# A change to a kernel

A Trainium2 kernel in raw Bass. Each change is traced through the code before it is run; then its result is given, and at the end why.

## The inputs

From the reference program:

~~~python
D_MODEL = 1024
BATCH = 1
SEQ = 256
DEPTH = 1
GRID_W = 64
CTX_LEN = 256
N_MOD = 6
NORM_EPS = 1e-6
MIX_WIDTH = D_MODEL
RET_HEADS = 4
RET_WIDTH = MIX_WIDTH // 2
RET_DV = RET_WIDTH // RET_HEADS
RET_DK = RET_DV // 2
RET_CHUNK = 128
DIFF_HEADS = 4
DIFF_WIDTH = MIX_WIDTH - RET_WIDTH
DIFF_DV = DIFF_WIDTH // DIFF_HEADS
DIFF_D = DIFF_DV // 2
Q_BLOCK = 128
ROPE_DIM = RET_DK
ROPE_BASE = 10000.0
RET_QK_COLS = RET_HEADS * RET_DK
IN_SPLITS = (RET_QK_COLS, 2 * RET_QK_COLS, 2 * RET_QK_COLS + RET_WIDTH, 2 * RET_QK_COLS + 2 * RET_WIDTH, 2 * RET_QK_COLS + 2 * RET_WIDTH + DIFF_WIDTH, 2 * RET_QK_COLS + 2 * RET_WIDTH + 2 * DIFF_WIDTH)
IN_COLS = 2 * RET_QK_COLS + 2 * RET_WIDTH + 3 * DIFF_WIDTH
PEER_HEADS = 8
PEER_NKEYS = 128
PEER_N_EXPERTS = PEER_NKEYS * PEER_NKEYS
PEER_QDIM = 256
PEER_HALF = PEER_QDIM // 2
PEER_TOPK = 16
PEER_BLOCK = 128
D_PLE = 256
D_MIX = 2 * D_MODEL
GM_WIDTH = D_MIX // 2
GM_HEADS = 8
GM_HEAD_DIM = GM_WIDTH // GM_HEADS
def setup_inputs(seed=0):
    out = dict(first_inputs(seed))
    for name, value in second_inputs(seed + 1).items():
        if name != "x":
            out[name + "_2"] = value
    return out
def setup_inputs(seed=0):
    import zlib
    import numpy as np
    out = dict(_drawn_inputs(seed))
    spreads = {}
    factors = {'norm1_g': 8.0,
     'norm2_g': 8.0,
     'ret_norm_g': 8.0,
     'diff_qk_norm_g': 8.0,
     'diff_lambda': 5.666,
     'diff_norm_g': 31.422,
     'peer_w_query': 3.233,
     'peer_sub_keys': 3.243,
     'peer_u': 3.617,
     'peer_v': 3.233,
     'gm_ln_g_2': 91.11,
     'gm_ln_b_2': 200.0,
     'conv_b_2': 29.878,
     'ple_norm_2': 200.0,
     'ple_b_gate_2': 200.0,
     'ffn1_norm_2': 8.0,
     'mix_norm_2': 4.573,
     'gm_b_s_2': 28.2,
     'gm_out_norm_2': 8.0,
     'dt_bias_2': 3.046,
     'a_log_2': 4.511,
     'd_skip_2': 52.971,
     'ssm_norm_2': 8.0,
     'ffn2_norm_2': 8.0,
     'p_2': 2.884,
     'ple_w_gate_2': 4.152,
     'ple_w_proj_2': 2.893}
    for name, (base, spread) in spreads.items():
        noise = np.random.default_rng([zlib.crc32(name.encode()), seed]).standard_normal(out[name].shape)
        drawn = base * np.exp(spread * noise) if base else spread * noise
        out[name] = __import__('jax').numpy.asarray(drawn.astype(out[name].dtype))
    for name, factor in factors.items():
        out[name] = (out[name] * factor).astype(out[name].dtype)
    return out
~~~

## The kernel

This version passes the check below. Parts that the changes do not touch are left out, as marked.

~~~python
from contextlib import ExitStack
import numpy as np
import concourse.bass as bass
from concourse import mybir
F32 = mybir.dt.float32
F32R = mybir.dt.float32r
BF16 = mybir.dt.bfloat16
U32 = mybir.dt.uint32
ALU = mybir.AluOpType
ACT = mybir.ActivationFunctionType
AXX = mybir.AxisListType.X
MUL, ADD, SUB, MAX, MIN, EQ = ALU.mult, ALU.add, ALU.subtract, ALU.max, ALU.min, ALU.is_equal
EPS = 1e-6
LAM_INIT = 0.8 - 0.6 * 1.0
NEG = -3.0e38
CH = 2048
NRAW = 4
HF = CH // 2
NH = 3
AHEAD = 2
NQ = 4
QI = 128 // NQ
# ... lines 23 to 36 left out
class Queue:
    def __init__(self, sem, serial):
        self.sem, self.serial, self.n, self.ops, self.seen = sem, serial, 0, [], {}
    def last(self):
        return (self.sem, self.n)
    def do(self, fn, after=(), alone=False):
        waits = []
        own = [self.last()] if self.serial and self.n and not alone else []
        for s, v in own + [t for t in after if t is not None]:
            if self.seen.get(s.name, 0) < v:
                self.seen[s.name] = v
                waits.append((s, v))
        self.n += 1
        self.ops.append((waits, fn, self.sem, 1))
        return (self.sem, self.n)
    def dma(self, sem, fn, after=()):
        self.ops.append((list(after), fn, sem, 16))
# ... lines 54 to 58 left out
def bc(ap, axis, n):
    a = ap.unsqueeze(axis)
    shape = list(a.shape)
    shape[axis] = n
    return a.broadcast_to(shape)
def program(nc, wall, cols_d, rows_d, bigrows_d, dist_d, x_d, ctx_d, pT_d, gws_d, out_d, n_chunks):
    with ExitStack() as es:
        def sb(name, *shape, dt=F32):
            return es.enter_context(nc.sbuf_tensor(name, [128, *shape], dt))
        def sem(name):
            return es.enter_context(nc.semaphore(name))
        V, A, P, T = (Queue(sem("s_v"), True), Queue(sem("s_a"), True), Queue(sem("s_p"), True),
                      Queue(sem("s_t"), False))
        def tt(out, a, b, op, after=(), q=V):
            return q.do(lambda e: e.tensor_tensor(out, a, b, op), after)
        def ts(out, a, s1, s2=None, op0=MUL, op1=None, after=(), q=V):
            if op1 is None:
                return q.do(lambda e: e.tensor_scalar(out, a, s1, None, op0), after)
            return q.do(lambda e: e.tensor_scalar(out, a, s1, s2, op0, op1), after)
        def stt(out, a, s, b, op0=MUL, op1=ADD, after=()):
            return V.do(lambda e: e.scalar_tensor_tensor(out, a, s, b, op0, op1), after)
        def cp(out, a, after=(), q=V):
            return q.do(lambda e: e.tensor_copy(out, a), after)
        def red(out, a, op=ADD, after=()):
            return V.do(lambda e: e.tensor_reduce(out, a, AXX, op), after)
        def rcp(out, a, after=()):
            return V.do(lambda e: e.reciprocal(out, a), after)
        def mset(ap, c, after=(), q=P):
            return q.do(lambda e: e.memset(ap, c), after)
        def act(out, a, func, scale=1.0, bias=None, acc=None, after=()):
            if bias is None:
                if acc is None:
                    return A.do(lambda e: e.activation(out, a, func, scale=scale), after)
                return A.do(lambda e: e.activation(out, a, func, scale=scale, accum_out=acc), after)
            if acc is None:
                return A.do(lambda e: e.activation(out, a, func, bias=bias, scale=scale), after)
            return A.do(lambda e: e.activation(out, a, func, bias=bias, scale=scale, accum_out=acc), after)
        def pe(mms, after=()):
            def go(e):
                for o, l, r, st, sp in mms:
                    last = e.matmul(o, l, r, start=st, stop=sp, skip_group_check=True)
                return last
            return T.do(go, after)
        def petr(trs, after=()):
# ... lines 103 to 107 left out
        PB = [es.enter_context(nc.psum_tensor(f"pb{i}", [128, 512], F32)) for i in range(8)]
# ... lines 109 to 111 left out
        HX = sb("HX", 2, 8, 256, dt=F32R)
        HC = sb("HC", 2, 8, 256, dt=F32R)
# ... lines 114 to 116 left out
        modT = sb("modT", 48, 2)
# ... lines 118 to 120 left out
        def col(name):
            return cols[:, COFF[name][0]:COFF[name][1]]
        def row(name):
            return rows[:, ROFF[name][0]:ROFF[name][1]]
        ident = col("ident")
# ... lines 126 to 128 left out
            def get(self, *shape, dt=None):
                n = 1
                for s in shape:
                    n *= s
                v = ar[:, self.at:self.at + n]
                self.at += n
                assert self.at <= AW, self.at
                if dt is not None:
                    v = v.bitcast(dt)
                if len(shape) == 2:
                    v = v.rearrange("p (a b) -> p a b", a=shape[0])
                if len(shape) == 3:
                    v = v.rearrange("p (a b c) -> p a b c", a=shape[0], b=shape[1])
                return v
# ... lines 143 to 151 left out
        IN, XIN = (s_in, 32), (s_x, 32)
        class Stream:
            n = made = 0
            ready, freed = {}, {}
            lo = V
        def split_next():
# ... lines 158 to 160 left out
            src = raw[:, n % NRAW, (u % 2) * HF:(u % 2 + 1) * HF]
            land = (s_raw[n % NRAW], 16 * (n // NRAW + 1))
            old = Stream.freed.get(u - NH)
            ta = act(w_hi[:, u % NH, :], src, ACT.Copy, after=[land, old])
# ... lines 165 to 176 left out
        def mm3(out, l, r, start, stop):
            return [(out, l[0], r[0], start, False), (out, l[0], r[1], False, False),
                    (out, l[1], r[0], False, stop)]
        def hi_lo(hi, lo, full, after):
            ta = act(hi, full, ACT.Copy, after=after)
            return tt(lo, full, hi.bitcast(F32), SUB, after=list(after) + [ta])
        def barrier():
            ends = [q.last() for q in (V, A, P, T) if q.n]
            return ends
        a1 = Arena()
        ctx = a1.get(2, 1024)
        scr = a1.get(1024)
        xn = a1.get(4, 1024)
# ... lines 190 to 195 left out
        kTr = a2.get(2, 512)
# ... lines 197 to 205 left out
        def pj(i, a, b):
            if i < 2:
                return pjx[:, i, a:b]
            o = CTX_AT[a // 512]
            return pjc[:, i - 2, a + o:b + o]
        lg = sm[:, 0:8]
        sa, sb_, sc, sd = sm[:, 8:24], sm[:, 24:40], sm[:, 40:56], sm[:, 56:57]
        lam = sm[:, 57:58]
        dma_early = []
        def softplus_neg(out, a, t1, t2, t3, sign, n_after=()):
# ... lines 216 to 218 left out
            ta = act(t1, t1, ACT.Exp, scale=-1.0, after=[tv])
            ts(t2, t1, 1.0, op0=ADD, after=[ta])
            tv = V.last()
            ta = act(t3, t2, ACT.Ln, after=[tv])
# ... lines 223 to 234 left out
        for h in range(4):
# ... lines 236 to 240 left out
            ta = act(mtmp[:, 1, :], dist[:, 3, :], ACT.Exp, scale=lb)
# ... lines 242 to 245 left out
        tv = red(sa[:, 0:2], mtmp[:, 0, 0:128].rearrange("p (a b) -> p a b", a=2))
        ta = act(sa[:, 0:2], sa[:, 0:2], ACT.Exp, after=[tv])
        tt(lam, sa[:, 0:1], sa[:, 1:2], SUB, after=[ta])
        t_lam = ts(lam, lam, LAM_INIT, op0=ADD)
        c2 = col("c2")
        mfree = [None] * 4
        ta = act(c2, c2, ACT.Silu, after=[IN])
        c4 = HX[:, :, :, :].rearrange("p a k t -> p (a k t)")[:, 0:1024].rearrange("p (k m) -> p k m", k=8)
        tz = V.do(lambda e: e.memset(HX[:, :, :, :].bitcast(F32).rearrange("p a k t -> p (a k t)")[:, 0:1024], 0.0))
        c2v = c2.rearrange("p (k j) -> p k j", j=2)
        t_c = hi_lo(c4[:, :, 0:2], c4[:, :, 2:4], c2v, [ta, tz])
        for g in range(12):
            for hh in range(4):
                w, rdy, u = half()
                wv = view(w, "p (k n) -> p k n", k=2)
                mms = []
                for kk in range(2):
                    for part in range(2):
                        mms.append((PB[g % 4][:, :], c4[:, 2 * hh + kk, :], wv[part][:, kk, :],
                                    hh == 0 and kk == 0 and part == 0, hh == 3 and kk == 1 and part == 1))
                Stream.freed[u] = tp = pe(mms, [rdy, t_c, mfree[g % 4]])
            mfree[g % 4] = act(mrow[0:4, g, :], PB[g % 4][0:4, :], ACT.Copy, after=[tp])
        pm = PB[4][:, 0:192].rearrange("p (n j) -> p n j", j=4)
        tp = petr([(pm[:, n, :], mrow[0:4, n // 4, (n % 4) * 128:(n % 4 + 1) * 128], ident[0:4, 0:4])
                   for n in range(48)], [A.last(), IN])
        for j in range(2):
# ... lines 272 to 314 stand in the diff
        for j in range(2):
            ts(G1[:, :, j], modT[:, 8:16, j], 1.0, op0=ADD)
# ... lines 317 to 327 stand in the diff
        def heads8(ap):
            return ap.rearrange("p (h d) -> p h d", d=64)
        w5 = xn[:, 0:2, :].rearrange("p a b -> p (a b)")
        s1, s2 = w5[:, 0:512], w5[:, 512:1024]
        r8 = sa[:, 0:8]
        def qk_norm(ap, g, after):
            tt(s1, ap, ap, MUL, after=after)
            red(r8, heads8(s1))
            tv = ts(r8, r8, 1.0 / 64, EPS, MUL, ADD)
            ta = act(r8, r8, ACT.Sqrt, after=[tv])
            tt(heads8(ap), heads8(ap), bc(qkg[:, g * 64:(g + 1) * 64], 1, 8), MUL)
            rcp(r8, r8, after=[ta])
            return tt(heads8(ap), heads8(ap), bc(r8, 2, 64), MUL)
        def rope(ap, i, after):
            cs = col("cos").rearrange("p (t d) -> p t d", t=2)[:, i, :]
            sn = col("sin").rearrange("p (t d) -> p t d", t=2)[:, i, :]
            tt(heads8(s1), heads8(ap), bc(cs, 1, 8), MUL, after=after)
# ... lines 345 to 347 left out
            for b in range(2):
                for a in range(2):
                    o_, x_, s_ = tv[:, :, a, b, :], xv[:, :, a, 1 - b, :], bc(sv[:, a, b, :], 1, 8)
                    V.do(lambda e, o_=o_, x_=x_, s_=s_: e.tensor_tensor(o_, x_, s_, MUL), alone=True)
            return tt(ap, s1, s2, ADD)
        def side1():
# ... lines 354 to 370 left out
            def gather_T(z, dst, srcs):
                b = 6 + z
                tp = petr([(PB[b][:, j * 128:(j + 1) * 128], s_, ident) for j, s_ in enumerate(srcs)],
                          t_qk + [fr[z]])
                fr[z] = act(dst, PB[b][:, 0:128 * len(srcs)], ACT.Copy, after=[tp])
            for m in range(2):
                gather_T(0, qTr[:, m, :], [pj(i, m * 128, (m + 1) * 128) for i in range(2)])
                gather_T(1, kTr[:, m, :], [pj(i, 256 + m * 128, 256 + (m + 1) * 128) for i in range(4)])
                yield
            for m in range(4):
                gather_T(0, qTd[:, m, :], [pj(i, 1536 + m * 128, 1664 + m * 128) for i in range(2)])
                gather_T(1, kTd[:, m, :], [pj(i, 2048 + m * 128, 2176 + m * 128) for i in range(4)])
                yield
        steps = side1()
        Stream.lo = P
        for pos_, g in enumerate([3, 4, 0, 1, 5, 2]):
            tiles = [0, 1] if g in (2, 3) else [0, 1, 2, 3]
            for hh in range(4):
                w, rdy, u = half()
                wv = view(w, "p (k n) -> p k n", k=2)
                mms = []
                for i in tiles:
                    c0 = 256 if (g == 0 and i >= 2) else 0
                    b = PB[4 * (pos_ % 2) + i]
                    src = HX if i < 2 else HC
                    i0 = (i % 2) * 128
                    for kk in range(2):
# ... lines 398 to 404 stand in the diff
                c0 = 256 if (g == 0 and i >= 2) else 0
                o, b = pj(i, g * 512 + c0, (g + 1) * 512), PB[4 * (pos_ % 2) + i][:, c0:512]
                bankfree[(pos_ % 2, i)] = act(o, b, ACT.Silu if g == 2 else ACT.Copy, after=[tp])
            t_grp[g] = [A.last()]
        for _ in steps:
            pass
        Stream.lo = V
        t_pj = [V.last(), A.last()]
        t_qT = [A.last()]
        PT = xn[:, 0:2, :]
        yv = xn[:, 2:4, :]
        free_y = None
        t_pt = [None, None]
        used = [None, None]
        for h in range(4):
            base, m = 64 * (h % 2), h // 2
            for jj in range(2):
                b = PB[2 + jj]
                mms = []
                for j in (2 * jj, 2 * jj + 1):
                    mms.append((b[:, (j % 2) * 256:(j % 2) * 256 + 256],
                                kTr[base:base + 64, m, j * 128:(j + 1) * 128], qTr[base:base + 64, m, :], True, True))
                tp = pe(mms, t_qT + [t_pt[jj]])
                t_pt[jj] = stt(PT[:, h % 2, jj * 512:(jj + 1) * 512], b[:, :], 0.125,
                               msk[:, h, jj * 512:(jj + 1) * 512], MUL, MUL, after=[tp, used[h % 2], A.last()])
            mms = []
            for i in range(2):
                for j in range(4):
                    mms.append((PB[4 + i][:, h * 128:(h + 1) * 128],
                                PT[:, h % 2, j * 256 + i * 128:j * 256 + i * 128 + 128],
                                pj(j, 512 + h * 128, 512 + (h + 1) * 128), j == 0, j == 3))
            used[h % 2] = pe(mms, [V.last()] + t_pj)
        t_y = T.last()
        for i in range(2):
            t_yf = cp(yv[:, i, 0:512], PB[4 + i][:, :], after=[t_y])
        E = [[pj(0, 0, 512), pj(1, 0, 512)], [pj(0, 1536, 2048), pj(1, 1536, 2048)]]
# ... lines 441 to 446 stand in the diff
        s_free = [t_pt[0], t_pt[0], t_pt[0], t_pt[1]]
        def scores(n):
            h, i, r = n // 2, n % 2, n % 2
            return [pe([(PB[2 * r + p][:, :], qTd[64 * p:64 * p + 64, h, i * 128:(i + 1) * 128],
                         kTd[64 * p:64 * p + 64, h, :], True, True)], t_qT + [s_free[2 * r + p]]) for p in range(2)]
        def exps(n, tps):
            r = n % 2
            for p in range(2):
                b = PB[2 * r + p]
                m_ = mx[:, 2 * r + p:2 * r + p + 1]
                red(m_, b[:, :], MAX, after=[tps[p]])
                tv = ts(m_, m_, -0.125)
                s_free[2 * r + p] = t_e[r] = act(E[r][p], b[:, :], ACT.Exp, scale=0.125, bias=m_,
                                                 acc=sums[:, 2 * r + p:2 * r + p + 1], after=[tv, t_y])
        def combine(n):
            r = n % 2
            r_ = rr[:, 2 * r:2 * r + 2]
            rcp(r_, sums[:, 2 * r:2 * r + 2], after=[t_e[r]])
            ts(r_[:, 1:2], r_[:, 1:2], lam, -1.0, MUL, MUL)
            ts(aa[r], E[r][0], r_[:, 0:1], after=[aa_used[r]])
            return stt(aa[r], E[r][1], r_[:, 1:2], aa[r])
        def turn_a(n, tv):
            r = n % 2
            b = PB[4 + r]
            aa_used[r] = tp = petr([(b[:, j * 128:(j + 1) * 128], aa[r][:, j * 128:(j + 1) * 128], ident)
                                    for j in range(4)], [tv, tr_free[r]])
            tr_free[r] = act(aT[r], b[:, :], ACT.Copy, after=[tp, aT_used[r]])
        def weigh(n):
            h, i, r = n // 2, n % 2, n % 2
            aT_used[r] = pe([(PB[6 + i][:, h * 128:(h + 1) * 128], aT[r][:, j * 128:(j + 1) * 128],
                              pj(j, 2560 + h * 128, 2560 + (h + 1) * 128), j == 0, j == 3) for j in range(4)],
                            [tr_free[r]])
        for n in range(2):
            exps(n, scores(n))
        for n in range(8):
            tv = combine(n)
            if n < 6:
                tps = scores(n + 2)
            turn_a(n, tv)
            if n:
# ... lines 487 to 513 stand in the diff
                for i in range(2):
# ... lines 515 to 543 stand in the diff
        a5.at = 8192
        skeep = a5.get(2048)
        qT = a5.get(16, 256)
        S = a5.get(16, 128)
        assert a5.at <= 16384
        xn3 = qT.rearrange("p a b -> p (a b)")[:, 0:2048].rearrange("p (a b) -> p a b", a=2)
        scr3 = qT.rearrange("p a b -> p (a b)")[:, 2048:3072]
# ... lines 551 to 563 left out
        gate5 = a3.get(1024)
# ... lines 565 to 569 left out
        wfull = a3.get(512)
        WR = HC[:, :, :, :].rearrange("p a k t -> p (a k t)")[:, 0:2048].rearrange("p (r s n) -> p r s n", r=2, s=2)
        assert a6.at <= past_choice
        one32 = a3.get(2048)
        oneB = one32.bitcast(BF16).rearrange("p (a b c) -> p a b c", a=2, b=TB)
# ... lines 575 to 607 stand in the diff
            Stream.freed[u] = tt(skeep[:, m * HF:(m + 1) * HF], w[0].bitcast(F32), w[1].bitcast(F32), ADD,
                                 after=[rdy])
        sk = skeep.rearrange("p (m n) -> p m n", m=16)
        i16 = col("iota")[:, 0:16]
        Ss = [S, one32.rearrange("p (a b) -> p a b", a=16)]
        t_ss = []
        for i in range(2):
            for q4 in range(4):
                tp = pe([(PB[q4][:, j * 128:(j + 1) * 128], qT[:, 4 * q4 + j, i * 128:(i + 1) * 128],
                          sk[:, 4 * q4 + j, :], True, True) for j in range(4)], t_q + [V.last(), A.last()])
                t_s = act(Ss[i][:, 4 * q4:4 * q4 + 4, :].rearrange("p a b -> p (a b)"), PB[q4][:, :], ACT.Copy,
                          after=[tp])
            t_ss.append(t_s)
        def top16(jobs, after):
            for half_ in range(2):
                c_ = slice(8 * half_, 8 * half_ + 8)
                for n_, (vals, idx, src) in enumerate(jobs):
                    V.do(lambda e, v_=vals[:, c_], s_=src: e.max(v_, s_), after, alone=n_ > 0)
                for n_, (vals, idx, src) in enumerate(jobs):
                    V.do(lambda e, v_=vals[:, c_], s_=src, i_=idx[:, c_]: e.max_index(i_, v_, s_), alone=n_ > 0)
                if half_ == 0:
                    for n_, (vals, idx, src) in enumerate(jobs):
                        V.do(lambda e, v_=vals[:, c_], s_=src: e.match_replace(s_, v_, s_, NEG), alone=n_ > 0)
# ... lines 631 to 638 left out
        for i in range(2):
            Stream.lo = P
            for c in range(8 * i, 8 * i + 8):
                ps, tp = u_mm(c)
# ... lines 643 to 654 left out
            ta = act(gsel, gsel, ACT.Exp, after=[tv])
# ... lines 656 to 658 left out
            for side in range(2):
# ... lines 660 to 666 left out
                for h in range(8):
                    o_ = oh[:, h, :].rearrange("p (a b) -> p a b", a=16)
                    V.do(lambda e, o_=o_, h=h: e.tensor_tensor(o_, bc(paf[:, h, :], 2, 16), bc(i16, 1, 16), EQ),
                         alone=h > 0)
                for h in range(8):
                    o_ = oh[:, h, :].rearrange("p (a b) -> p a b", a=16)
                    V.do(lambda e, o_=o_, h=h, side=side: e.tensor_tensor(o_, o_, bc(ixf[:, 2 * h + side, :], 1, 16), MUL),
                         alone=h > 0)
# ... lines 675 to 678 left out
        for i, (src, rdy) in enumerate([(selC, sel0), (sel, sel_ready)]):
# ... lines 680 to 692 left out
        def one_hots(q, b):
# ... lines 694 to 697 left out
            tb_ = V.do(lambda e: e.tensor_tensor(oneB[:, r], bc(iota, 1, TB), bc(selT[:, 1, t0:t1], 2, 128), EQ),
                       alone=True)
# ... lines 700 to 703 left out
        def g_block(q, b, t_one, dst_free):
            r = b % 2
            mms = [(PB[6 + r][:, j * QI:(j + 1) * QI], oneB[:, r, j, :], oneA[:, r, k, j, :], k == 0, k == 2)
# ... lines 707 to 717 left out
        def make_w(c, src, t_src):
            q, i1 = c // 16, (2 * c) % QI
            wv = wfull.rearrange("p (i t) -> p i t", i=2)
# ... lines 721 to 723 left out
        def v_part(c, tw):
            for m in range(2):
                w, rdy, u = half()
                mms = []
# ... lines 728 to 733 left out
                Stream.freed[u] = afree[c % 2] = pe(mms, [rdy, tw])
        tw = make_w(0, act0[:, 0, :], t_act0)
        made = {0: one_hots(1, 0)}
        for c in range(64):
# ... lines 738 to 740 left out
            ps = None
            if 16 <= c + 1 < 64:
                ps, tu = u_mm(c + 1)
# ... lines 744 to 747 left out
            if c < 63:
                if ps is None:
                    tw = make_w(c + 1, act0[:, c + 1, :], t_act0)
                else:
                    ufree[(c + 1) % 2] = act(actb[:, (c + 1) % 2, :], ps, ACT.Gelu,
                                             after=[tu, wdone.get(c - 1)])
                    tw = make_w(c + 1, actb[:, (c + 1) % 2, :], ufree[(c + 1) % 2])
        tp = T.last()
        for i in range(2):
# ... lines 757 to 765 stand in the diff
            sg = a.get(2, 512)
            mfull = a.get(512)
# ... lines 768 to 775 stand in the diff
            bfree = [None, None]
            def gu(c):
# ... lines 778 to 784 stand in the diff
                        tv = tt(mfull, sg[:, c % 2, :], PB[b][:, :], MUL, after=[ta, tp])
                        bfree[c % 2] = hi_lo(mid[:, c % 2, 0, :], mid[:, c % 2, 1, :], mfull, [tv, dfree[c % 2]])
                return bfree[c % 2]
            def down(c, tm):
                for m in range(2):
                    w, rdy, u = half()
                    mms = []
                    for i in range(2):
                        a_ = m * 256 + i * 128
                        for hf in range(2):
                            mms += mm3(PB[2 * i + hf][:, :], [mid[:, c % 2, s_, a_:a_ + 128] for s_ in range(2)],
                                       [v_[:, hf * 512:(hf + 1) * 512] for v_ in w], c == 0 and m == 0,
                                       c == 10 and m == 1)
                    Stream.freed[u] = dfree[c % 2] = pe(mms, [rdy, tm])
            tm = gu(0)
            for c in range(11):
                nx = gu(c + 1) if c < 10 else None
                down(c, tm)
                tm = nx
# ... lines 804 to 810 stand in the diff
        u = a.get(2, 1024)
        v = a.get(2, 1024)
        z = a.get(2, 1024)
        xbT = a.get(12, 260)
        cvT = a.get(12, 256)
        big = a.get(2048)
        gw = a.get(8, 128)
        xs = a.get(2, 1024)
# ... lines 819 to 831 left out
        xn_ = xs
        scr_ = y[:, 0, :]
        lnst = a.get(16)
        tmp = a.get(3, 32)
        BIG = (s_big, 16)
# ... lines 837 to 844 stand in the diff
        t_gw = P.do(lambda e: e.affine_select(out=gw, in_=gw, pattern=[[0, 8], [1, 128]], compare_op=ALU.is_ge,
                                              fill=0.0, base=0, channel_multiplier=-1), [(s_gw, 16)])
        dtw = col("dtw").rearrange("p (k n) -> p k n", k=8)
        dtp = HC[:, :, :, :].rearrange("p a k t -> p (a k t)")[:, 0:256].rearrange("p (s k n) -> p s k n", s=2, k=8)
        t_dw = hi_lo(dtp[:, 0], dtp[:, 1], dtw, bar)
# ... lines 850 to 856 stand in the diff
                mms += mm3(PB[6][:, i * 16:(i + 1) * 16], hl(k, i), [dtp[:, s_, k, :] for s_ in range(2)],
                           k == 0, k == 7)
        t_dt = pe(mms, t_h + [t_dw])
        t_ev = {}
        def side():
            for i in range(2):
                tt(dt[:, i, :], PB[6][:, i * 16:(i + 1) * 16], row("dtb"), ADD, after=[t_dt])
            dtf = dt.rearrange("p a b -> p (a b)")
            softplus_neg(tmp[:, 0, :], dtf, tmp[:, 1, :], tmp[:, 2, :], dta.rearrange("p a b -> p (a b)"), 1)
            cp(dtf, tmp[:, 0, :])
            ta = act(an, row("alog"), ACT.Exp)
            ts(an, an, -1.0, after=[ta])
            t_dta = tt(dta, dt, bc(an, 1, 2), MUL)
            tp = pe([(PB[7][:, i * 16:(i + 1) * 16], col("tri"), dta[:, i, :], True, True) for i in range(2)], [t_dta])
            yield
            cw = col("convw").rearrange("p (m k) -> p m k", k=4)
            cb_ = col("convb")
            for m in range(12):
                tv = ts(cvT[:, m, :], xbT[:, m, 4:260], cw[:, m, 3:4], cb_[:, m:m + 1], MUL, ADD, after=[t_zero])
                for k in range(3):
                    tv = stt(cvT[:, m, :], xbT[:, m, 1 + k:257 + k], cw[:, m, k:k + 1], cvT[:, m, :])
                t_cv = act(cvT[:, m, :], cvT[:, m, :], ACT.Silu, after=[tv])
                if m == 0:
                    tv = cp(acs, PB[7][:, 0:32].rearrange("p (a b) -> p a b", a=2), after=[tp])
# ... lines 881 to 886 left out
            free = {4: None, 5: None}
# ... lines 888 to 911 left out
            for i in range(2):
                tv = ts(v[:, i, :], v[:, i, :], lnst[:, i:i + 1], op0=SUB)
                ta = act(y[:, i, :], v[:, i, :], ACT.Square, acc=lnst[:, 2 + i:3 + i], after=[tv])
            yield
            tv = ts(lnst[:, 2:4], lnst[:, 2:4], 1.0 / 1024, EPS, MUL, ADD, after=[ta])
            ta = act(lnst[:, 2:4], lnst[:, 2:4], ACT.Sqrt, after=[tv])
# ... lines 918 to 938 left out
            for h in range(16):
# ... lines 940 to 949 left out
                if h % 8 == 7:
                    s_ = slice(g_ * 512, (g_ + 1) * 512)
# ... lines 952 to 965 left out
        steps = side()
        gfree_ = [None, None]
        for gi, (name, dst, f) in enumerate([("v", v, ACT.Gelu), ("v", v, ACT.Gelu), ("u", u, ACT.Gelu),
                                             ("u", u, ACT.Gelu), ("z", z, ACT.Silu), ("z", z, ACT.Silu)]):
            b0 = 2 * (gi % 2)
            for hh in range(4):
                w, rdy, uu = half()
                wv = view(w, "p (k n) -> p k n", k=2)
                mms = []
# ... lines 975 to 987 left out
        for _ in steps:
            pass
        Stream.lo = V
        for i in range(2):
            tt(y[:, i, :], y[:, i, :], z[:, i, :], MUL, after=[t_ev["z"]])
        tp = T.last()
        sq = xdt
        for i in range(2):
            act(sq[:, i, :], u[:, i, :], ACT.Square, acc=lnst[:, 4 + i:5 + i], after=[V.last(), tp])
            for g_ in range(2):
                act(sq[:, i, g_ * 512:(g_ + 1) * 512], y[:, i, g_ * 512:(g_ + 1) * 512], ACT.Square,
                    acc=lnst[:, 6 + 2 * i + g_:7 + 2 * i + g_])
        ts(lnst[:, 4:6], lnst[:, 4:6], 1.0 / 1024, EPS, MUL, ADD, after=[A.last()])
        tv = ts(lnst[:, 6:10], lnst[:, 6:10], 1.0 / 512, EPS, MUL, ADD)
        ta = act(lnst[:, 4:10], lnst[:, 4:10], ACT.Sqrt, after=[tv])
        rcp(lnst[:, 4:10], lnst[:, 4:10], after=[ta])
        for i in range(2):
            ts(u[:, i, :], u[:, i, :], lnst[:, 4 + i:5 + i])
            for g_ in range(2):
                s_ = slice(g_ * 512, (g_ + 1) * 512)
                ts(y[:, i, s_], y[:, i, s_], lnst[:, 6 + 2 * i + g_:7 + 2 * i + g_])
        catg = col("catg")
        cat = [HX, HC]
        def out_cat(k0):
            def go(k, ps, tp):
# ... lines 1013 to 1027 stand in the diff
        xn_ = a.get(2, 1024)
        scr_ = a.get(1024)
        gt = a.get(2, 1024)
        big2 = a.get(2048)
        pT = a.get(2, 256)
# ... lines 1033 to 1041 stand in the diff
                tt(gt[:, i, s_], PB[2 * i + hf][:, :], big2[:, s_], ADD, after=[tp, (s_big, 32)])
        act(gt, gt, ACT.Sigmoid, after=[V.last()])
        pf = pT.rearrange("p a b -> p (a b)")
        pr = HC[:, :, :, :].rearrange("p a k t -> p (a k t)")[:, 0:1024].rearrange("p (s k t) -> p s k t", s=2, k=2)
# ... lines 1046 to 1052 stand in the diff
                tt(gt[:, i, s_], gt[:, i, s_], PB[4 + 2 * i + hf][:, :], MUL, after=[tp, A.last()])
            tt(x[:, i, :], x[:, i, :], gt[:, i, :], ADD)
        for i in range(2):
            act(scr_, x[:, i, :], ACT.Square, acc=rs[:, i:i + 1], after=[V.last()])
        tv = ts(rs[:, 0:2], rs[:, 0:2], 1.0 / 1024, EPS, MUL, ADD, after=[A.last()])
        ta = act(rs[:, 0:2], rs[:, 0:2], ACT.Sqrt, after=[tv])
        rcp(rs[:, 0:2], rs[:, 0:2], after=[ta])
        for i in range(2):
            stt(gt[:, i, :], x[:, i, :], rs[:, i:i + 1], big2[:, 1024:2048], MUL, MUL)
        P.dma(s_out, lambda e: e.dma_start(out_d.rearrange("(i p) d -> p i d", p=128), gt), [V.last()])
        assert Stream.n == 2 * n_chunks, Stream.n
        block = es.enter_context(nc.Block())
        @block.sync
        def _(e):
# ... lines 1067 to 1069 left out
            for n in range(n_chunks):
                if n == 2:
                    e.dma_start(x[:, :, :], x_d.rearrange("(i p) d -> p i d", p=128)).then_inc(s_x, 16)
                    e.dma_start(ctx, ctx_d.rearrange("(i p) d -> p i d", p=128)).then_inc(s_x, 16)
                if n >= NRAW:
                    for s_, v_ in released[n - NRAW]:
                        e.wait_ge(s_, v_)
                e.dma_start(raw[:, n % NRAW, :], wall[n]).then_inc(s_raw[n % NRAW], 16)
        @block.tensor
        def _(e):
            T.run(e)
        @block.scalar
        def _(e):
            A.run(e)
        @block.vector
        def _(e):
            V.run(e)
        @block.gpsimd
        def _(e):
# ... lines 1089 to 1168 left out
~~~

## The check

Each version is built for the chip and then run in the instruction-level simulator with its race detector on. The run must end, and the outputs must be finite and agree with the reference within bounds. A version can fail by a data race, a semaphore race, a deadlock, NaN or inf, wrong values, a read of memory that it has not written, or a refusal by the build. The simulator fills memory that was never written with NaN and refuses most reads of bytes that still belong to an earlier tile.

## Change 1, to the kernel above

~~~diff
--- before.py
+++ after.py
@@ -272,43 +272,48 @@
             tt(modT[:, :, j], pm[:, :, j], col("bmod"), ADD, after=[tp])
             t_mod = tt(modT[:, :, j], modT[:, :, j], pm[:, :, 2 + j], ADD)
         rs = sm[:, 58:62]
-        def norm_T(srcs, after, gcols, scols, xn_, scr_, nf=1024, outs=None):
+        def norm_T(srcs, each, after, xn_, scr_, outs, nf=1024):
             nt = len(srcs)
             for i, s in enumerate(srcs):
-                ta = act(scr_, s, ACT.Square, acc=rs[:, i:i + 1], after=after)
+                ta = act(scr_, s, ACT.Square, acc=rs[:, i:i + 1], after=list(after) + [each[i]])
             tv = ts(rs[:, 0:nt], rs[:, 0:nt], 1.0 / nf, EPS, MUL, ADD, after=[ta])
             ta = act(rs[:, 0:nt], rs[:, 0:nt], ACT.Sqrt, after=[tv])
-            rcp(rs[:, 0:nt], rs[:, 0:nt], after=[ta])
+            tv = rcp(rs[:, 0:nt], rs[:, 0:nt], after=[ta])
+            t_xn = []
             for i, s in enumerate(srcs):
-                tv = ts(xn_[:, i, :], s, rs[:, i:i + 1])
-            turn(lambda i, k: xn_[:, i, k * 128:(k + 1) * 128], nt, 8, gcols, scols, outs, [tv])
-        def turn(src, nt, nk, gcols, scols, outs, after):
-            free = {}
-            for k in range(nk):
-                b = 4 + k % 4
+                if i % 2:
+                    t_xn.append(act(xn_[:, i, :], s, ACT.Copy, scale=rs[:, i:i + 1], after=[tv]))
+                else:
+                    t_xn.append(ts(xn_[:, i, :], s, rs[:, i:i + 1], after=after))
+            return turn(lambda i, k: xn_[:, i, k * 128:(k + 1) * 128], nt, range(8), outs, t_xn, banks=(5, 6, 7))
+        def turn(src, nt, ks, outs, after, banks=(4, 5, 6, 7)):
+            free, toks, pend = {}, [], []
+            for n, k in enumerate(ks):
+                b = banks[n % len(banks)]
                 tp = petr([(PB[b][:, i * 128:(i + 1) * 128], src(i, k), ident) for i in range(nt)],
                           list(after) + [free.get(b)])
                 w = 128 * nt
-                free[b] = outs(k, PB[b][:, 0:w], tp)
-        fsc = sb("fsc", 2, 256)
+                free[b], rest = outs(k, PB[b][:, 0:w], tp)
+                if pend:
+                    toks.append(pend.pop()())
+                pend.append(rest)
+            return toks + [pend.pop()()]
+        fsc = sb("fsc", 3, 256)
         class Fs:
             n = 0
-            used = [None, None]
         def split_out(ps, hi, lo, gain, shift, after):
-            r = Fs.n % 2
+            f = fsc[:, Fs.n % 3, :]
             Fs.n += 1
-            f = fsc[:, r, :]
             if shift is None:
                 tf = ts(f, ps, gain, after=after)
-            elif r:
-                tf = act(f, ps, ACT.Identity, scale=gain, bias=shift, after=list(after) + [Fs.used[r]])
             else:
                 tf = ts(f, ps, gain, shift, MUL, ADD, after=after)
-            Fs.used[r] = hi_lo(hi, lo, f, [tf])
-            return Fs.used[r]
-        def evac_h(gc, scx):
+            ta = act(hi, f, ACT.Copy, after=[tf])
+            return tf, lambda: V.do(lambda e: e.tensor_tensor(lo, f, hi.bitcast(F32), SUB), [tf, ta], alone=True)
+        def evac_h(gc, scx, after=()):
             def go(k, ps, tp):
-                return split_out(ps, HX[:, 0, k, :], HX[:, 1, k, :], gc(k), scx(k) if scx else None, [tp])
+                return split_out(ps, HX[:, 0, k, :], HX[:, 1, k, :], gc(k), scx(k) if scx else None,
+                                 [tp] + list(after))
             return go
         G1 = sc[:, 0:16].rearrange("p (k j) -> p k j", j=2)
         G2 = sa[:, 0:8]
@@ -317,11 +322,11 @@
             tt(G1[:, :, j], G1[:, :, j], col("n1"), MUL)
         t_g1 = V.last()
         def out1(k, ps, tp):
-            split_out(ps[:, 0:256], HX[:, 0, k, :], HX[:, 1, k, :], G1[:, k, 0:1], modT[:, k, 0:1],
-                      [tp, t_g1, t_mod])
+            _, fin = split_out(ps[:, 0:256], HX[:, 0, k, :], HX[:, 1, k, :], G1[:, k, 0:1], modT[:, k, 0:1],
+                               [tp, t_g1, t_mod])
+            fin()
             return split_out(ps[:, 256:512], HC[:, 0, k, :], HC[:, 1, k, :], G1[:, k, 1:2], modT[:, k, 1:2], [tp])
-        norm_T([x[:, 0, :], x[:, 1, :], ctx[:, 0, :], ctx[:, 1, :]], [XIN], None, None, xn, scr, outs=out1)
-        t_h = [V.last(), A.last()]
+        t_hk = norm_T([x[:, 0, :], x[:, 1, :], ctx[:, 0, :], ctx[:, 1, :]], [XIN] * 4, [], xn, scr, out1)
         bankfree = {}
         t_grp = {}
         qkg = row("qkg")
@@ -398,7 +403,8 @@
                         k = 2 * hh + kk
                         mms += mm3(b[:, c0:512], [src[:, s_, k, i0:i0 + 128] for s_ in range(2)],
                                    [v_[:, kk, c0:512] for v_ in wv], k == 0, k == 7)
-                Stream.freed[u] = tp = pe(mms, [rdy] + t_h + [bankfree.get((pos_ % 2, i)) for i in tiles])
+                Stream.freed[u] = tp = pe(mms, [rdy, t_hk[2 * hh + 1]] +
+                                          [bankfree.get((pos_ % 2, i)) for i in tiles])
                 if pos_:
                     next(steps, None)
             for i in tiles:
@@ -441,6 +447,12 @@
         aa = [pj(0, 2048, 2560), pj(1, 2048, 2560)]
         aT = [pj(2, 2048, 2560), pj(3, 2048, 2560)]
         mx, sums, rr = sa[:, 0:4], sa[:, 4:8], sa[:, 8:12]
+        r16 = sb_[:, 0:16]
+        ysq = kTr
+        mg = col("mixg")
+        t_mg = ts(mg[:, 4:8], mg[:, 4:8], 1.0 - LAM_INIT)
+        def heads4(ap):
+            return ap.rearrange("p (h d) -> p h d", d=128)
         t_e = [None, None]
         aa_used, aT_used, tr_free = [None, None], [None, None], [t_yf, t_yf]
         e_free = [None, None]
@@ -487,27 +499,38 @@
                 weigh(n - 1)
             if n < 6:
                 exps(n + 2, tps)
+            if n in (2, 3):
+                y_ = yv[:, n - 2, 0:512]
+                tt(ysq[:, n - 2, :], y_, y_, MUL, after=[t_y])
+                red(r16[:, 4 * n - 8:4 * n - 4], heads4(ysq[:, n - 2, :]))
+            if n == 6:
+                tv = ts(r16[:, 0:8], r16[:, 0:8], 1.0 / 128, EPS, MUL, ADD)
+                ta = act(r16[:, 0:8], r16[:, 0:8], ACT.Sqrt, after=[tv])
+                rcp(r16[:, 0:8], r16[:, 0:8], after=[ta])
+                for i in range(2):
+                    yh = heads4(yv[:, i, 0:512])
+                    tt(yh, yh, bc(r16[:, 4 * i:4 * i + 4], 2, 128), MUL)
+                    t_ret = tt(yv[:, i, 0:512], yv[:, i, 0:512], pj(i, 1024, 1536), MUL)
         weigh(7)
-        for i in range(2):
-            cp(yv[:, i, 512:1024], PB[6 + i][:, :], after=[T.last()])
-        ysq = pj(0, 0, 1024)
-        r16 = sa[:, 0:16]
-        for i in range(2):
-            tt(ysq, yv[:, i, :], yv[:, i, :], MUL)
-            red(r16[:, 8 * i:8 * i + 8], ysq.rearrange("p (h d) -> p h d", d=128))
-        tv = ts(r16, r16, 1.0 / 128, EPS, MUL, ADD)
-        ta = act(r16, r16, ACT.Sqrt, after=[tv])
-        rcp(r16, r16, after=[ta])
-        for i in range(2):
-            yh = yv[:, i, :].rearrange("p (h d) -> p h d", d=128)
-            tt(yh, yh, bc(r16[:, 8 * i:8 * i + 8], 2, 128), MUL)
-            tt(yv[:, i, 0:512], yv[:, i, 0:512], pj(i, 1024, 1536), MUL)
-        mg = col("mixg")
-        ts(mg[:, 4:8], mg[:, 4:8], 1.0 - LAM_INIT)
-        t_yn = [V.last(), T.last()]
-        turn(lambda i, k: yv[:, i, k * 128:(k + 1) * 128], 2, 8, None, None, evac_h(lambda k: mg[:, k:k + 1], None), t_yn)
-        t_h = [V.last(), A.last()]
-        def tok_major(nk, banks, lhs, after, per=2, first=True, last=True):
+        t_av = [aT_used[0], aT_used[1]]
+        t_cp = [act(yv[:, i, 512:1024], PB[6 + i][:, :], ACT.Copy, after=t_av) for i in range(2)]
+        def y_block(i, k):
+            return yv[:, i, k * 128:(k + 1) * 128]
+        out3 = evac_h(lambda k: mg[:, k:k + 1], None, [t_mg])
+        t_hk = turn(y_block, 2, range(4), out3, [t_ret] + tr_free, banks=(4, 5))
+        for i in range(2):
+            y_ = yv[:, i, 512:1024]
+            tt(ysq[:, i, :], y_, y_, MUL, after=[t_cp[i]])
+            red(r16[:, 8 + 4 * i:12 + 4 * i], heads4(ysq[:, i, :]))
+        tv = ts(r16[:, 8:16], r16[:, 8:16], 1.0 / 128, EPS, MUL, ADD)
+        ta = act(r16[:, 8:16], r16[:, 8:16], ACT.Sqrt, after=[tv])
+        rcp(r16[:, 8:16], r16[:, 8:16], after=[ta])
+        for i in range(2):
+            yh = heads4(yv[:, i, 512:1024])
+            tv = tt(yh, yh, bc(r16[:, 8 + 4 * i:12 + 4 * i], 2, 128), MUL)
+        t_hk += turn(y_block, 2, range(4, 8), out3, [tv] + t_hk + t_cp, banks=(6, 7, 4, 5))
+        t_s = list(s_free)
+        def tok_major(nk, banks, lhs, t_k, after=(), steps=None):
             for k in range(nk):
                 w, rdy, u = half()
                 mms = []
@@ -515,29 +538,38 @@
                     for hf in range(2):
                         mms += mm3(PB[banks[2 * i + hf]][:, :], lhs(k, i), [v_[:, hf * 512:(hf + 1) * 512] for v_ in w],
                                    k == 0, k == nk - 1)
-                Stream.freed[u] = pe(mms, [rdy] + list(after))
+                Stream.freed[u] = pe(mms, [rdy, t_k[k]] + list(after))
+                if steps is not None:
+                    for _ in range(2):
+                        next(steps, None)
             return T.last()
         def hl(k, i):
             return [HX[:, s_, k, i * 128:(i + 1) * 128] for s_ in range(2)]
-        def row_of(colap, dst, dg, banks):
+        def row_of(colap, dst, dg, banks, after):
+            used_ = [None, None]
             for k in range(8):
-                tv = ts(dg[:, k % 2, :], ident, colap(k), after=[T.last()])
-                tp = pe([(PB[banks[k // 4]][:, (k % 4) * 128:(k % 4 + 1) * 128], ones, dg[:, k % 2, :], True, True)],
-                        [tv, t_ones, A.last()])
+                tv = ts(dg[:, k % 2, :], ident, colap(k), after=[used_[k % 2]])
+                yield
+                used_[k % 2] = tp = pe([(PB[banks[k // 4]][:, (k % 4) * 128:(k % 4 + 1) * 128], ones, dg[:, k % 2, :],
+                                         True, True)], [tv] + after)
             for b in range(2):
                 cp(dst[:, b * 512:(b + 1) * 512], PB[banks[b]][:, :], after=[tp])
         gate = pjx[:, 0, 2048:3072]
         ones = pj(0, 1024, 1152)
         dg = pj(1, 1152, 1408).rearrange("p (a b) -> p a b", a=2)
-        t_ones = mset(ones, 1.0, after=t_yn)
-        row_of(lambda k: modT[:, 16 + k, 0:1], gate, dg, [4, 5])
-        tp = tok_major(8, [0, 1, 2, 3], hl, t_h)
+        t_ones = mset(ones, 1.0, after=[t_ret])
+        steps = row_of(lambda k: modT[:, 16 + k, 0:1], gate, dg, [4, 5], [t_ones] + t_hk)
+        tp = tok_major(8, [0, 1, 2, 3], hl, t_hk, t_s, steps)
+        for _ in steps:
+            pass
         yo = pj(1, 0, 512)
+        t_x = []
         for i in range(2):
             for hf in range(2):
                 tt(yo, PB[2 * i + hf][:, :], gate[:, hf * 512:(hf + 1) * 512], MUL, after=[tp])
-                tt(x[:, i, hf * 512:(hf + 1) * 512], x[:, i, hf * 512:(hf + 1) * 512], yo, ADD)
-        bar = barrier()
+                tv = tt(x[:, i, hf * 512:(hf + 1) * 512], x[:, i, hf * 512:(hf + 1) * 512], yo, ADD)
+            t_x.append(tv)
+        bar = [A.last(), P.last(), T.last()]
         a3 = Arena()
         G = a3.get(2, 256, QI)
         a5 = Arena()
@@ -575,33 +607,44 @@
         ts(G2, modT[:, 32:40, 0], 1.0, op0=ADD, after=bar)
         tt(G2, G2, col("n2"), MUL)
         t_g2 = V.last()
-        out2 = evac_h(lambda k: G2[:, k:k + 1], lambda k: modT[:, 24 + k, 0:1])
-        norm_T([x[:, 0, :], x[:, 1, :]], bar + [t_g2], None, None, xn3, scr3, outs=out2)
-        t_h = [V.last(), A.last()]
+        out2 = evac_h(lambda k: G2[:, k:k + 1], lambda k: modT[:, 24 + k, 0:1], [t_g2])
+        t_hk = norm_T([x[:, 0, :], x[:, 1, :]], t_x, bar, xn3, scr3, out2)
+        t_h = t_hk
         ones = G[:, 0, 0:4, :].rearrange("p a b -> p (a b)")
         dg = G[:, 0, 8:16, :].rearrange("p a b -> p (a b)").rearrange("p (a b) -> p a b", a=2)
-        t_ones = mset(ones, 1.0, after=bar)
-        row_of(lambda k: modT[:, 40 + k, 0:1], gate5, dg, [4, 5])
-        t_row = [V.last()]
-        def feat_major(nchunks, dst, after, banks, evac):
+        t_ones = mset(ones, 1.0, after=bar + [t_x[1]])
+        steps = row_of(lambda k: modT[:, 40 + k, 0:1], gate5, dg, [4, 5], [t_ones] + t_h)
+        def feat_major(nchunks, t_k, banks, evac, steps=None):
             free = {}
             for c in range(nchunks):
                 b = banks[c % len(banks)]
                 for m in range(2):
-                    tp = feat_half(PB[b][:, m * 256:(m + 1) * 256], list(after) + [free.get(b)])
+                    tp = feat_half(PB[b][:, m * 256:(m + 1) * 256], [free.get(b)], t_k if c == m == 0 else None)
                 free[b] = evac(c, PB[b][:, :], tp)
-        def feat_half(out, after):
+                if steps is not None:
+                    for _ in range(2):
+                        next(steps, None)
+        def feat_half(out, after, t_k=None):
             w, rdy, u = half()
             wv = view(w, "p (k n) -> p k n", k=8)
             mms = []
             for k in range(8):
-                mms += mm3(out, [v_[:, k, :] for v_ in wv], [HX[:, s_, k, :] for s_ in range(2)], k == 0, k == 7)
-            Stream.freed[u] = tp = pe(mms, [rdy] + list(after))
+                m_ = mm3(out, [v_[:, k, :] for v_ in wv], [HX[:, s_, k, :] for s_ in range(2)], k == 0, k == 7)
+                if t_k is None:
+                    mms += m_
+                else:
+                    tp = pe(m_, [rdy, t_k[k]] + list(after))
+            if t_k is None:
+                tp = pe(mms, [rdy] + list(after))
+            Stream.freed[u] = tp
             return tp
         def ev_q(c, ps, tp):
             o = qT[:, 2 * c:2 * c + 2, :].rearrange("p a b -> p (a b)")
             return act(o, ps, ACT.Copy, after=[tp]) if c % 2 else cp(o, ps, after=[tp])
-        feat_major(8, None, t_h + t_row, [6, 7], ev_q)
+        feat_major(8, t_h, [2, 3], ev_q, steps)
+        for _ in steps:
+            pass
+        t_row = [V.last()]
         t_q = [V.last(), A.last()]
         for m in range(2):
             w, rdy, u = half()
@@ -757,9 +800,9 @@
             for hf in range(2):
                 yo = actb[:, 0, :]
                 tt(yo, PB[2 * i + hf][:, :], gate5[:, hf * 512:(hf + 1) * 512], MUL, after=[tp])
-                tt(x[:, i, hf * 512:(hf + 1) * 512], x[:, i, hf * 512:(hf + 1) * 512], yo, ADD)
+                t_x[i] = tt(x[:, i, hf * 512:(hf + 1) * 512], x[:, i, hf * 512:(hf + 1) * 512], yo, ADD)
         def ffn(gname):
-            bar = barrier()
+            bar = [A.last(), P.last(), T.last()]
             a = Arena()
             xn_ = a.get(2, 1024)
             scr_ = a.get(1024)
@@ -768,8 +811,7 @@
             mid = HC[:, :, :, :].rearrange("p a k t -> p (a k t)")[:, 0:2048].rearrange(
                 "p (r s n) -> p r s n", r=2, s=2)
             g = col(gname)
-            norm_T([x[:, 0, :], x[:, 1, :]], bar, None, None, xn_, scr_, outs=evac_h(lambda k: g[:, k:k + 1], None))
-            t_h = [V.last(), A.last()]
+            t_k = norm_T([x[:, 0, :], x[:, 1, :]], t_x, bar, xn_, scr_, evac_h(lambda k: g[:, k:k + 1], None))
             gfree_, ufree_, dfree = None, None, [None, None]
             prev = None
             bk = [(4, 5), (6, 7)]
@@ -778,7 +820,8 @@
                 for part in range(2):
                     b = bk[c % 2][part]
                     for m in range(2):
-                        tp = feat_half(PB[b][:, m * 256:(m + 1) * 256], t_h + [bfree[c % 2]])
+                        tp = feat_half(PB[b][:, m * 256:(m + 1) * 256], [bfree[c % 2]] if c > 1 else t_k[-4:],
+                                       t_k if c == part == m == 0 else None)
                     if part == 0:
                         ta = act(sg[:, c % 2, :], PB[b][:, :], ACT.Silu, after=[tp, bfree[c % 2]])
                     else:
@@ -804,7 +847,7 @@
             for i in range(2):
                 for hf in range(2):
                     xs = x[:, i, hf * 512:(hf + 1) * 512]
-                    stt(xs, PB[2 * i + hf][:, :], 0.5, xs, MUL, ADD, after=[T.last()])
+                    t_x[i] = stt(xs, PB[2 * i + hf][:, :], 0.5, xs, MUL, ADD, after=[T.last()])
         ffn("f1")
         bar = barrier()
         a = Arena()
@@ -837,8 +880,8 @@
         P.dma(s_big, lambda e: e.dma_start(big[:, 0:2048], bigrows_d[0:2048].partition_broadcast(128)), bar)
         P.dma(s_gw, lambda e: e.dma_start(gw, gws_d.rearrange("p (h t) -> p h t", h=8)), bar)
         g = col("mixn")
-        norm_T([x[:, 0, :], x[:, 1, :]], bar, None, None, xn_, scr_, outs=evac_h(lambda k: g[:, k:k + 1], None))
-        t_h = [V.last(), A.last()]
+        t_hk = norm_T([x[:, 0, :], x[:, 1, :]], t_x, bar, xn_, scr_, evac_h(lambda k: g[:, k:k + 1], None))
+        t_h = t_hk
         Stream.lo = P
         mset(xbT[:, :, 0:4], 0.0, after=bar)
         t_zero = P.last()
@@ -850,7 +893,7 @@
         def ev_xb(c, ps, tp):
             o = xbT[:, 2 * c:2 * c + 2, 4:260]
             return cp(o, ps.rearrange("p (a b) -> p a b", a=2), after=[tp])
-        feat_major(6, None, t_h, [4, 5], ev_xb)
+        feat_major(6, t_h, [4, 5], ev_xb)
         mms = []
         for i in range(2):
             for k in range(8):
@@ -1013,15 +1056,14 @@
                 H_ = cat[k0 // 8]
                 return split_out(ps, H_[:, 0, k, :], H_[:, 1, k, :], catg[:, k0 + k:k0 + k + 1], None, [tp])
             return go
-        turn(lambda i, k: u[:, i, k * 128:(k + 1) * 128], 2, 8, None, None, out_cat(0), [V.last()])
-        turn(lambda i, k: y[:, i, k * 128:(k + 1) * 128], 2, 8, None, None, out_cat(8), [V.last(), A.last()])
-        t_cat = [V.last(), A.last()]
+        t_hk = turn(lambda i, k: u[:, i, k * 128:(k + 1) * 128], 2, range(8), out_cat(0), [V.last(), tp])
+        t_hk += turn(lambda i, k: y[:, i, k * 128:(k + 1) * 128], 2, range(8), out_cat(8), [V.last(), A.last()])
         tp = tok_major(16, [0, 1, 2, 3], lambda k, i: [cat[k // 8][:, s_, k % 8, i * 128:(i + 1) * 128] for s_ in range(2)],
-                       t_cat)
+                       t_hk, [gfree_[0], gfree_[1]])
         for i in range(2):
             for hf in range(2):
                 xx = x[:, i, hf * 512:(hf + 1) * 512]
-                tt(xx, PB[2 * i + hf][:, :], xx, ADD, after=[tp])
+                t_x[i] = tt(xx, PB[2 * i + hf][:, :], xx, ADD, after=[tp])
         ffn("f2")
         bar = barrier()
         a = Arena()
@@ -1033,9 +1075,9 @@
         g = col("plen")
         P.dma(s_big, lambda e: e.dma_start(big2, bigrows_d[2048:4096].partition_broadcast(128)), bar)
         P.dma(s_pt, lambda e: e.dma_start(pT, pT_d.rearrange("p (k t) -> p k t", k=2)), bar)
-        norm_T([x[:, 0, :], x[:, 1, :]], bar, None, None, xn_, scr_, outs=evac_h(lambda k: g[:, k:k + 1], None))
-        t_h = [V.last(), A.last()]
-        tp = tok_major(8, [0, 1, 2, 3], hl, t_h)
+        t_hk = norm_T([x[:, 0, :], x[:, 1, :]], t_x, bar, xn_, scr_, evac_h(lambda k: g[:, k:k + 1], None))
+        t_h = t_hk
+        tp = tok_major(8, [0, 1, 2, 3], hl, t_h, bar)
         for i in range(2):
             for hf in range(2):
                 s_ = slice(hf * 512, (hf + 1) * 512)
@@ -1046,7 +1088,7 @@
         t_p = hi_lo(pr[:, 0].rearrange("p k t -> p (k t)"), pr[:, 1].rearrange("p k t -> p (k t)"), pf,
                     [(s_pt, 16)] + bar)
         tp = tok_major(2, [4, 5, 6, 7], lambda k, i: [pr[:, s_, k, i * 128:(i + 1) * 128] for s_ in range(2)],
-                       t_h + [t_p])
+                       [t_p] * 2, t_h)
         for i in range(2):
             for hf in range(2):
                 s_ = slice(hf * 512, (hf + 1) * 512)
~~~

### Trace

1. The diff, in order.
- `norm_T`: takes per-row `each` tokens, puts odd rows of `xn_` on the scalar queue, uses banks 5-7.
- `turn`: returns one token per k and delays the low-part subtraction by one k.
- `fsc`: three slots. `split_out` returns the PSUM-read token and a closure.
- Projections wait on `t_hk[2*hh+1]`.
- Attention: `r16` moves to `sb_`, `ysq` to `kTr`; retention normalisation goes into the loop at n=2, 3, 6; `turn` is split into two runs of four k.
- `tok_major`, `row_of`, `feat_major`, `feat_half`: per-k tokens, interleaved generator.
- Two `bar` lists lose V; `t_x` replaces it.
- ffn, mixer, cat and final stages get matching arguments.

2. `split_out` slots. Does a third `ts(f,…)` overwrite data still being read? With one split per k, V holds ts0, ts1, fin0, ts2, fin1, ts3. ts3 reuses slot 0. Its readers are the A copy of 0 and fin0; fin0 waited `[tf, ta]`, and ts2 waited `V.last()`, which was fin0. In `out1` there are two per k: 0a slot 0 (fin at once), 0b slot 1, 1a slot 2 (fin at once), 1b slot 0, then fin 0b reads slot 1, then 2a takes slot 1 after it. Each slot is free when taken.

3. `alone=True` on fin drops the own-queue wait. It reads `f` and `hi`, both named in `[tf, ta]`, and writes only `lo`. The Trainium skill says the Vector engine is strict FIFO and that a same-engine read after write needs a semaphore; `tf` is that one. Its neighbour ts(n+1) touches another slot.

4. Does a per-k token cover the A-written high part? fin waits `ta`, so a T wait on fin covers hi and lo. In `out1`, the token is fin 0b, later on V than fin 0a, so HX and HC of that k are both covered. `t_hk[2*hh+1]` gives 1, 3, 5, 7, matching k = 2hh+kk.

5. Bank release in `turn`: `free[b]` is now `tf`, the V read of PSUM. Nothing else reads the bank; in `out1` the second `ts` is returned and V's serial waits cover the first. Pos 0 writes banks 0 and 1, whose `mrow` copies T already waited for through `A.last()`. Pos 1 writes 4-7 after T waited `t_hk[7]` at hh=3. Bank 4's `pm` reads precede that V token.

6. `norm_T`, odd rows: `act(xn_[:, i, :], s, ACT.Copy, scale=rs…, after=[tv])` has a per-partition scale, legal on ScalarE. A waited `after + each[i]` during Square; `tv` is the reciprocal. Even rows on V in the first call have no XIN, but V waited A's Sqrt, which follows all four XIN waits. Closed.

7. Attention loop, n=2 and 3: `ysq = kTr`, shape 2x512. T's last reads of `kTr` end by `t_y`, and the product waits `[t_y]`. Columns are 4n-8: 0:4, then 4:8. `mx`, `sums`, `rr` stay in `sa`, columns 8:20 of `sm`; `r16` is columns 24:40. At n=6 the gate `pj(i,1024,1536)` was written by A; V waited `A.last()` in the retention loop. E and aa lie at 0:512, 1536:2560, disjoint.

8. End of attention: `t_av` holds weigh(6) for r=0 and weigh(7) for r=1, so both PB[6] and PB[7] are complete before A copies them. The first `turn` uses banks 4, 5 after `tr_free`, both A evacuations. The second uses 6, 7, 4, 5 after `t_cp` and the earlier `t_hk`. Each covers the last reader. HX is overwritten only after `tp` of a later transpose, behind T's projection reads in order. The mixg factor is scaled before use, under `t_mg`; values match the old formula.

9. `tok_major` on banks 0-3 waits `t_s`, the last four exp reads; each exp waited the V maximum over the same bank. `t_hk` has 4+4=8 entries. `row_of` advances twice per k: `ts`, then its matmul plus the next `ts`; the ninth step runs the last matmul and both copies. `dg` slot reuse waits `used_[k%2]`. Banks 4, 5 are free by `t_hk`. `ones` overwrites the gate after `t_ret`; `gate` overwrites aa and value columns after `tp`, later on T than their reads.

10. `bar` without V: can A write scratch while V finishes row 1 of x? Of V's tokens, A's first Square waits `t_x[0]` only. V still uses `yo = pj(1,0,512)` and `gate`. `scr3` is arena 12288-13312. The lines placing `pjx` are left out, so overlap cannot be decided there. The printed lines otherwise place the P memset after `t_x[1]`, and V's own `xn3` write is in V order; row 1 of `xn3` on A follows the reciprocal.

11. The same question in `ffn`: scratch is 2048-3072, inside G's 16384 words. `gate5` comes after G; `actb` is live in the expert loop beside G, so it lies outside. For f2, V's row 1 additions touch only x and PSUM. Banks 5-7 against V's reads of 0-3 are distinct.

12. `feat_half` with `t_k`: eight separate `pe` calls, k=0 starts, k=7 stops, `freed` takes the last. The second half's start flag clears its bank's written-bits, per the Trainium skill, but the first half is finished by then, and `row_of` uses other banks. Banks 2, 3 were read by V before the norm tokens T waited for. `ev_q` overwrites `xn3`/`scr3` after `tp`, beyond the transposes.

13. ffn `gu`: c=0 and 1 wait `t_k[-4:]`, covering last reads of banks 5-7; bank 4's older readers precede the `t_xn` tokens. Later trips wait `bfree`. Mixer: c=1 on bank 5 comes after T waited `t_h[7]`. `t_h` remains a list for `t_h + [t_dw]`.

14. Cat and final: 8+8=16 tokens for `tok_major(16)`; banks 0-3 wait `gfree_`, whose assignment is left out, but the transposes before it also waited V and A ends. The final `tok_major` passes `bar` with V, the two-step one passes `[t_p]*2` and `t_h`. Every token is created before its waiter, so no cycle forms. `fsc` grows by 1 KiB; the total cannot be formed.

15. No fault is found in the printed lines. The riskiest new access is A's `scr_` write after `t_x[0]` under a `bar` without V; row 1's remaining V accesses in `ffn` lie outside it, while the first use rests on arena placement not printed. The forecast is a pass.

Verdict before the run: it passes the check (chance of passing: 81 in 100).

### Result

The version passed the check.

## Why change 1 passed

A near version failed with a data race:

~~~text
RaceCondition: Single-core race (core 0)
READ(fsc) without proper synchronization with prior op WRITE(fsc) which is DVE instruction #100, but this READ is only synchronized with DVE instructions through #99.
Prior Instruction I-18338 : DVE TensorScalarPtr wait:S[s_v]>=99 out=[dt.float32@fsc_set+256:[[512, 128], [1, 256]]] in=[dt.float32@pb5_set+256:[[512, 128], [1, 256]], dt.float32@sm_set+43:[[64, 128], [1, 1]], dt.float32@modT_set+3:[[96, 128], [1, 1]]] op0=AluOpType.mult reverse0=False op1=AluOpType.add reverse1=False apply_transpose=False is_tensor_scalar_addr=False is_scalar_tensor_tensor=False is_tensor_tensor_scan=False negate_second_output=False  update:S[s_v]++1
[cut]
~~~

From that version to this one:

~~~diff
--- before.py
+++ after.py
@@ -286,5 +286,5 @@
                 else:
                     t_xn.append(ts(xn_[:, i, :], s, rs[:, i:i + 1], after=after))
-            return turn(lambda i, k: xn_[:, i, k * 128:(k + 1) * 128], nt, range(8), outs, t_xn)
+            return turn(lambda i, k: xn_[:, i, k * 128:(k + 1) * 128], nt, range(8), outs, t_xn, banks=(5, 6, 7))
         def turn(src, nt, ks, outs, after, banks=(4, 5, 6, 7)):
             free, toks, pend = {}, [], []
@@ -299,9 +299,9 @@
                 pend.append(rest)
             return toks + [pend.pop()()]
-        fsc = sb("fsc", 2, 256)
+        fsc = sb("fsc", 3, 256)
         class Fs:
             n = 0
         def split_out(ps, hi, lo, gain, shift, after):
-            f = fsc[:, Fs.n % 2, :]
+            f = fsc[:, Fs.n % 3, :]
             Fs.n += 1
             if shift is None:
@@ -310,5 +310,5 @@
                 tf = ts(f, ps, gain, shift, MUL, ADD, after=after)
             ta = act(hi, f, ACT.Copy, after=[tf])
-            return tf, lambda: V.do(lambda e: e.tensor_tensor(lo, f, hi.bitcast(F32), SUB), [ta], alone=True)
+            return tf, lambda: V.do(lambda e: e.tensor_tensor(lo, f, hi.bitcast(F32), SUB), [tf, ta], alone=True)
         def evac_h(gc, scx, after=()):
             def go(k, ps, tp):
@@ -642,5 +642,5 @@
             o = qT[:, 2 * c:2 * c + 2, :].rearrange("p a b -> p (a b)")
             return act(o, ps, ACT.Copy, after=[tp]) if c % 2 else cp(o, ps, after=[tp])
-        feat_major(8, t_h, [6, 7], ev_q, steps)
+        feat_major(8, t_h, [2, 3], ev_q, steps)
         for _ in steps:
             pass
~~~

The weakest place is `out1`, the only caller that makes two splits per k: the first `fin()` runs at once, the second is held in `pend` until after the next k's splits. The deciding rule comes from the code: a slot of `fsc` must not be rewritten before its held subtraction has read it.

With `fsc = sb("fsc", 3, 256)`, splits 0a, 0b, 1a, 1b take slots 0, 1, 2, 0. Held 0b then reads slot 1 untouched, and 2a takes slot 1 only after it, through V's own-queue wait.

The near version had two slots, so 1b took slot 1 while 0b was still pending. The message's writer fits 1b: `modT_set+3` is k=1, j=1, the source is the second half of `pb5`, and the output is `fsc_set+256`, slot 1. It is DVE #100.

The message does not name the reader; likely it is the subtraction of 0b, the next V instruction. It is `alone`, and its `ta` was already covered when 1a's `fin()` waited for a later A value. It therefore emits no wait past #99. Even in strict order it would subtract from 1b's data, so the values would be wrong too (not run).

On a chip. No chip run of this version is shown, and a pass in the simulator leaves that open.

The trace in hindsight. Step 2 decided it: it ran `out1` as slots 0, 1, 2, 0 and placed the held read of slot 1 before 2a reuses it, which is exactly where the two-slot version failed. Steps 10 and 11 lean on arena placement that is left out, and step 14 partly on the left-out assignment of `gfree_`; the result settles those doubts for the simulator only.

To carry over. When a change delays a read of a rotating scratch buffer, count the writes issued between a slot's fill and its delayed read in the caller that fills most per step, and compare that with the slot count.
